# A change to a kernel

A Trainium2 kernel in Tile. Each change is traced through the code before it is run; then its result is given, and at the end why.

## The inputs

From the reference program:

~~~python
D_MODEL = 1024
BATCH = 1
SEQ = 256
DEPTH = 2
BLOCK = 128
NORM_EPS = 1e-6
SWA_WINDOW = 128
SWA_HEADS = 4
SWA_KV_HEADS = 2
SWA_HEAD_DIM = 64
CONV_WIDTH = 256
CONV_K = 3
MLA_HEADS = 4
MLA_Q_RANK = 256
MLA_KV_RANK = 128
MLA_NOPE_DIM = 64
MLA_ROPE_DIM = 32
MLA_V_DIM = 64
ROPE_THETA = 10000.0
SB_HEADS = 4
SB_HEAD_DIM = 64
GROUP_WIDTH = 256
N_GROUPS = 4
D_MIX = GROUP_WIDTH * N_GROUPS
A_Q = SWA_HEADS * SWA_HEAD_DIM
A_KV = SWA_KV_HEADS * SWA_HEAD_DIM
SB_W = SB_HEADS * SB_HEAD_DIM
IN_SIZES = (A_Q, A_KV, A_KV,
            CONV_WIDTH, CONV_WIDTH, CONV_WIDTH,
            MLA_Q_RANK, MLA_KV_RANK, MLA_ROPE_DIM,
            SB_W, SB_W, SB_W,
            D_MIX)
D_IN = int(sum(IN_SIZES))
SPLIT_IDX = [int(v) for v in np.cumsum(IN_SIZES)[:-1]]
N_META = 16
DN_HEADS = 4
DN_DK = 128
DN_DV = 128
DN_KEY = DN_HEADS * DN_DK
DN_VAL = DN_HEADS * DN_DV
CONV_W = 4
CHUNK = 64
SA_HEADS = 8
SA_DH = 64
SA_W = SA_HEADS * SA_DH
IDX_HEADS = 8
IDX_DH = 64
K_MAX = 256
def setup_inputs(seed=0):
    out = dict(first_inputs(seed))
    for name, value in second_inputs(seed + 1).items():
        if name != "x":
            out[name + "_2"] = value
    return out
def setup_inputs(seed=0):
    import zlib
    import numpy as np
    out = dict(_drawn_inputs(seed))
    spreads = {}
    factors = {'attn_sinks': 2.828,
     'conv_b': 4.582,
     'mla_q_norm': 2.947,
     'dn_norm_g_2': 8.0,
     'b_grp_2': 8.0,
     'b_rtr_2': 7.144}
    for name, (base, spread) in spreads.items():
        noise = np.random.default_rng([zlib.crc32(name.encode()), seed]).standard_normal(out[name].shape)
        drawn = base * np.exp(spread * noise) if base else spread * noise
        out[name] = __import__('jax').numpy.asarray(drawn.astype(out[name].dtype))
    for name, factor in factors.items():
        out[name] = (out[name] * factor).astype(out[name].dtype)
    return out
~~~

## The kernel

This version passes the check below. Parts that the changes do not touch are left out, as marked.

~~~python
import numpy as np
import concourse.bass as bass
import concourse.tile as tile
from concourse import mybir
F = mybir.dt.float32
FR = mybir.dt.float32r
BF = mybir.dt.bfloat16
I32 = mybir.dt.int32
AF = mybir.ActivationFunctionType
OP = mybir.AluOpType
AX = mybir.AxisListType
PSUM = bass.MemoryType.PSUM
NEG = -1.0e30
D = 1024
TM1 = 256
CAP = 64
MAIN = 64
EPS = 1e-6
WARM0 = 20
ASIDE = ({0: (0,), 1: (), 2: ()}, {1: (), 2: ()})
EARLY = (0, 0), (0, 1)
RING2 = 12, 13
FIRSTW = 3
PIECE = 512
# ... lines 25 to 27 left out
GORD = (1, 3, 2, 0)
SEQ = (1, "conv", 3, 2, 0)
PAIRS = [*range(0, 16), *range(32, 48), *range(16, 32), *range(48, 64)]
SWAP = [(i + 16) % 32 for i in range(32)]
# ... lines 32 to 43 left out
    same = (j // 64) == (i // 64)
# ... lines 45 to 53 left out
    pair = np.array(PAIRS)[np.arange(128) % 64][None, :]
# ... lines 55 to 66 left out
_C = _consts()
MASKS = ["lt", "causal_neg", "window_neg", "dn_a", "dn_l", "lev1", "lev2", "lev4", "lev8", "lev16", "lev32", "lev1t", "ident"]
FIRST = ["freq", "eps6", "one", "ident"]
# ... lines 70 to 73 left out
NFIRST = sum(_COFF[_k][1] for _k in FIRST)
CONST = np.concatenate([_C[_k] for _k in _COFF], 1)
CMASK = np.concatenate([_C[_k] for _k in MASKS], 1)
# ... lines 77 to 89 left out
TT = ((0, 16), (16, 144), (144, 272))
ALPHA = float((2.0 * 2) ** 0.25)
def _cols(w, idx):
    return w[:, idx].reshape(8, 128, len(idx)).transpose(1, 0, 2).reshape(128, -1)
# ... lines 94 to 172 left out
class K:
    def __init__(self, tc, ins, outs):
        self.tc, self.nc, self.ins, self.outs = tc, tc.nc, ins, outs
        self.flip = 0
        self.ring = 4
    def c(self, name):
        o, n = _COFF[name]
        return self.cst[:, o:o + n]
    def b(self, name):
        o = MASKS.index(name) * 128
        return self.mask[:, o:o + 128]
    def ps(self, tag="ps"):
        return self.pp.tile([128, 512], F, name=tag, tag=tag, bufs=4)
    def sb(self, pool):
        def make(shape, name, dt=F, tag=None, bufs=1):
            n = int(np.prod(shape[1:])) * (2 if dt == BF else 4) * bufs
            self.rec[tag or name] = max(n, self.rec.get(tag or name, 0))
            return pool.tile(shape, dt, name=name, tag=tag or name, bufs=bufs)
        self.rec = {}
        return make
    def evac(self, out, in_, eng=None):
        nc = self.nc
        if eng is None:
            self.flip ^= 1
            eng = "a" if self.flip else "v"
        if eng == "a":
            nc.scalar.copy(out, in_)
        else:
            nc.vector.tensor_copy(out, in_)
    def setup(self, ctx):
        nc, tc = self.nc, self.tc
        self.cp = ctx.enter_context(tc.tile_pool(name="const", bufs=1))
        self.wp = ctx.enter_context(tc.tile_pool(name="wring", bufs=1))
        self.rp = ctx.enter_context(tc.tile_pool(name="resid", bufs=1))
        x = [self.rp.tile([128, 1024], F, name=f"x{t}", tag=f"h{t + 1}") for t in range(2)]
        self.pp = ctx.enter_context(tc.tile_pool(name="psum", bufs=4, space=PSUM))
        self.cst = self.cp.tile([128, CONST.shape[1]], F, name="cst")
        self.pos_i = self.cp.tile([128, 2], I32, name="pos_i")
        self.vec1 = [self.cp.tile([128, V1N], F, name=f"vec1_{l}") for l in range(2)]
        self.vec2 = [self.cp.tile([128, V2N], F, name=f"vec2_{l}") for l in range(2)]
# ... lines 213 to 216 left out
        nc.sync.dma_start(x[1], self.ins["x"][1])
        self.small = self.sb(self.cp)
        self.h0 = self.rp.tile([128, 1024], F, name="h0", tag="h0")
        self.junk = self.cp.tile([128, 512], BF, name="junk")
        self.ident = self.c("ident")
        self.mask = self.cp.tile([128, CMASK.shape[1]], BF, name="mask")
        self.identb, self.causb, self.windb = self.b("ident"), self.b("causal_neg"), self.b("window_neg")
        self.onesb = self.cp.tile([128, 128], BF, name="onesb")
        nc.vector.memset(self.onesb, 1.0)
        self.zerob = self.cp.tile([128, 128], BF, name="zerob")
        nc.vector.memset(self.zerob, 0.0)
        self.mhalf = self.cp.tile([128, 8], F, name="mhalf")
        nc.vector.memset(self.mhalf, -0.5)
        return x
    def warm(self, n):
        p = self.ps().rearrange("p (i c) -> p i c", i=4)
        for i in range(n):
            m = self.nc.tensor.matmul(p, self.zerob, self.zerob[:, None, :].to_broadcast([128, 4, 128]), start=True, stop=True)
            self.tc.keep_in_program_order(m)
    def late(self, raw):
        nc = self.nc
        nc.sync.dma_start(self.cst[:, NFIRST:], self.ins["cst"][:, NFIRST:])
        nc.sync.dma_start(self.vec1[1], self.ins["vec1"][1])
        nc.sync.dma_start(self.h0[:16], self.ins["meta"])
        for l in range(2):
            nc.sync.dma_start(self.vec2[l], self.ins["vec2"][l])
        nc.sync.dma_start(raw, self.ins["cmask"])
        nc.vector.tensor_copy(self.mask, raw)
    def wtile(self, src, cols, k=8):
        w = self.wp.tile([128, 2048], F, name="w", tag="w", bufs=self.ring)
        self.nc.sync.dma_start(w[:, :k * cols], src)
        return w[:, :k * cols].rearrange("p (k c) -> p k c", k=k)
    def wsplit(self, sb, src, cols, k=8, tags=None, aside=0):
        nc = self.nc
        n = k * cols
        w = self.wp.tile([128, 2048], F, name="w", tag="w", bufs=self.ring)
        nc.sync.dma_start(w[:, :n], src)
        if tags:
            hi, lo = (sb([128, 2048], t, FR) for t in tags)
# ... lines 256 to 258 left out
        for a in range(0, n, step):
            b = min(a + step, n)
            nc.scalar.copy(hi[:, a:b], w[:, a:b])
            m = b if aside == 2 else a if aside else a + (b - a) * 3 // 4
            if m > a:
                nc.vector.tensor_sub(lo[:, a:m], w[:, a:m], hi[:, a:m].bitcast(F))
            if m < b:
                nc.gpsimd.tensor_sub(lo[:, m:b], w[:, m:b], hi[:, m:b].bitcast(F))
        v = lambda x: x[:, :n].rearrange("p (k c) -> p k c", k=k)
        return v(hi), v(lo)
    def act_set(self, name):
        return self.tc.keep_in_program_order(self.nc.scalar.preload_act_table_set(name)).ins
    def rsqrt(self, out, in_, scale, eps, mul=1.0):
        nc = self.nc
        nc.scalar.activation(out, in_, AF.Ln, bias=self.c(eps)[:in_.shape[0]], scale=scale)
        nc.scalar.activation(out, out, AF.Exp, scale=-0.5)
    def rope_tables1(self, tmp):
        nc = self.nc
        self.cs1 = self.cp.tile([128, 2, 2, 16], F, name="cs1")
# ... lines 278 to 300 left out
    def block1(self, x):
        with self.tc.tile_pool(name="act1", bufs=1, reuse_waits="tile") as ap:
# ... lines 303 to 320 left out
    def sums1(self, sb, x, t):
        ss = sb([128, 2], "ss", bufs=2)
        for hf in range(2):
            self.nc.scalar.activation(sb([128, 512], "junkx", BF, tag="bc"), x[t][:, hf * 512:(hf + 1) * 512], AF.Square,
                                      accum_out=ss[:, hf:hf + 1])
        return ss
    def rs1(self, sb, ss, n=128, eps=EPS):
        nc = self.nc
        b = sb([128, 1], "rsb", bufs=3)[:n]
        nc.vector.tensor_scalar(b, ss[:n, 0:1], 1.0 / D, eps, op0=OP.mult, op1=OP.add)
        rs = sb([128, 1], "rs", bufs=3)[:n]
        nc.scalar.activation(rs, ss[:n, 1:2], AF.Ln, bias=b, scale=1.0 / D)
        self.rooted = nc.scalar.activation(rs, rs, AF.Exp, scale=-0.5)
        return rs
    def scale1(self, sb, x, t, first=False):
# ... lines 336 to 363 left out
    def layer1(self, l, x, sb):
# ... lines 365 to 368 left out
        V = lambda k, i=0: vec[:, V1OFF[k] + i:V1OFF[k] + i + 1]
# ... lines 370 to 376 left out
        def unit(u):
# ... lines 378 to 389 left out
            return ready[u]
        def fm(u, half, p=None):
            w = unit(u)
            p = self.ps("mm")[:, :256] if p is None else p
            c = slice(half * 128, half * 128 + 128)
            for j, (a, b) in enumerate(((w[0], hh), (w[0], hl), (w[1], hh))):
                for k in range(8):
                    nc.tensor.matmul(p, a[:, k, c], b[:, k], start=j == 0 and k == 0, stop=j == 2 and k == 7)
            return p
        def tm(u, t, n):
            w = unit(u)
            p = self.ps("mm")[:, :n]
            s = slice(t * 128, (t + 1) * 128)
            for j, (a, b) in enumerate(((hh, w[0]), (hl, w[0]), (hh, w[1]))):
                for k in range(8):
                    nc.tensor.matmul(p, a[:, k, s], b[:, k], start=j == 0 and k == 0, stop=j == 2 and k == 7)
            return p
# ... lines 407 to 420 left out
        for i, (u, half) in enumerate(((0, 0), (0, 1), (1, 0))):
# ... lines 422 to 450 left out
        def gate(g):
            p = self.ps("mm")
            for i in range(2):
                fm(9 + g, i, p[:, i * 256:(i + 1) * 256])
                if i:
                    self.silu(sg[:, 2 * g:2 * g + 2].rearrange("p i q -> p (i q)"), p, sb([128, 512], "ge"))
                yield
            here.add(("g", g))
# ... lines 459 to 463 left out
                bc = sb([128, 256], "bc")
# ... lines 465 to 491 left out
        def wait(*names):
            while not all(n in here for n in names):
                yield
# ... lines 495 to 515 left out
        def softmax(t, ps, scale, sinks):
            P = (k4("P1") if t else k2("P0")).rearrange("p (h k) -> p h k", h=4)
# ... lines 518 to 520 left out
            nm = sb([128, 4], "nm", bufs=4)
# ... lines 522 to 566 left out
        def attend():
# ... lines 568 to 603 left out
            for i in range(2):
                H = slice(i, 4, 2)
# ... lines 606 to 642 left out
            for hp in range(2):
                H = slice(2 * hp, 2 * hp + 2)
# ... lines 645 to 672 left out
            def c_terms(h):
                r = slice(64 * (h % 2), 64 * (h % 2) + 64)
                return [(qn[r, h // 2], kn[r, h // 2]), (qr[r, h // 2], kr[r])]
# ... lines 676 to 695 left out
            def a_terms(h):
                r = slice(64 * (h // 2), 64 * (h // 2) + 64)
                return [(aq[r, h % 2], ak[r])]
# ... lines 699 to 706 left out
        def norms():
            for g in GORD:
                yield from wait(g, ("g", g))
                finish(g)
                yield
# ... lines 712 to 718 left out
        gm = self.wp.tile([128, 2048], F, name="gm", tag="w", bufs=self.ring) if l else None
        gpost = gm[:, :1024] if l else sb([128, 1024], "gpost")
        src = self.ins["npost"]
# ... lines 722 to 729 left out
                        acc[t, hf] = self.ps("mm")
# ... lines 731 to 737 left out
        def sums(t, hf, ss):
            p = acc[t, hf]
            nc.scalar.activation(self.junk, p, AF.Square, accum_out=ss[:, hf:hf + 1])
            nc.vector.tensor_mul(mx[t][:, hf * 512:(hf + 1) * 512], p, gpost[:, hf * 512:(hf + 1) * 512])
        def add(t, ss):
            rs = self.rs1(small, ss)
            for hf in range(2):
                c = slice(hf * 512, (hf + 1) * 512)
                nc.vector.scalar_tensor_tensor(x[t][:, c], mx[t][:, c], rs, x[t][:, c], op0=OP.mult, op1=OP.add)
# ... lines 747 to 765 left out
        def post():
            sums(1, 0, ssq[1])
            add(1, ssq[1])
        return post
    def silu(self, out, p, e):
        nc = self.nc
        nc.scalar.activation(e, p, AF.Exp, scale=-1.0)
        nc.scalar.activation(e, e, AF.Ln, bias=self.c("one")[:e.shape[0]])
        nc.scalar.activation(e, e, AF.Exp, scale=-1.0)
        nc.vector.tensor_mul(out, e, p)
    def rpow(self, out, in_, scale, eps):
        nc = self.nc
        n = in_.shape[0]
        nc.gpsimd.tensor_scalar(out, in_, scale, eps, op0=OP.mult, op1=OP.add)
        nc.gpsimd.tensor_tensor(out, out, self.mhalf[:n, :in_.shape[1]], op=OP.pow)
    def rows(self, dst, l, name):
        src = self.ins["rows2"]
        off = src.offset + (l * 4 + ROWS2.index(name)) * 1024
        self.nc.scalar.dma_start(dst, bass.AP(tensor=src.tensor, offset=off, ap=[[0, 128], [512, 2], [1, 512]]))
        return [dst[:, 0], dst[:, 1]]
    def turned(self, h, tiles):
        res = {}
        for t in tiles:
            n = TT[t][1] - TT[t][0]
            for q in range(2):
                p = res[t, q] = self.ps()
                for c in range(4):
                    self.nc.tensor.transpose(p[:, c * 128:c * 128 + n], h[t][:n, (4 * q + c) * 128:(4 * q + c + 1) * 128],
                                             self.ident[:n, :n])
        return res
    def transposed(self, dst, h, tiles, lo=None, eng=None, got=None):
        nc = self.nc
        for (t, q), p in (got or self.turned(h, tiles)).items():
            a, b = TT[t]
            v = p.rearrange("p (c n) -> p c n", c=4)[:, :, :b - a]
            o = dst[:, 4 * q:4 * q + 4, a:b]
            if lo is None:
                self.evac(o, v, eng)
            else:
                nc.scalar.copy(o, v)
                nc.vector.tensor_sub(lo[:, 4 * q:4 * q + 4, a:b], v, o.bitcast(F))
    def spreads(self, u, s, n, between=None):
        nc = self.nc
        nm, q = s[:n, 2:3], s[:, 3:5]
        nc.vector.tensor_scalar(nm, s[:n, 0:1], s[:n, 1:2], -1.0 / D, op0=OP.add, op1=OP.mult)
        for hf in range(2):
            nc.scalar.activation(self.junk[:n], u[hf][:n], AF.Square, bias=nm, accum_out=q[:n, hf:hf + 1])
        if between:
            between(nm)
        return nm, self.rs1(self.small, q, n, 1e-5)
    def layernorm(self, items, g, b):
        nc = self.nc
        todo = []
        def scale(o, v, n, nm, aside):
            for hf in range(2):
                if hf not in aside:
                    nc.vector.scalar_tensor_tensor(o[hf], v[hf], nm, g[hf][:n], op0=OP.add, op1=OP.mult)
        for out, u, s, n, spread, aside in items:
            v, o = [x[:n] for x in u], [out[:n, hf * 512:(hf + 1) * 512] for hf in range(2)]
            nm, rs = spread or self.spreads(u, s, n, lambda nm: scale(o, v, n, nm, aside))
            for hf in aside:
                nb = s[:n, 5:6]
                nc.gpsimd.tensor_mul(nb, nm, rs)
                nc.scalar.activation(v[hf], v[hf], AF.Identity, bias=nb, scale=rs)
                nc.gpsimd.tensor_mul(v[hf], v[hf], g[hf][:n])
                nc.gpsimd.tensor_add(o[hf], v[hf], b[hf][:n])
            todo.append((v, o, n, nm, rs, aside, spread))
        for v, o, n, nm, rs, aside, spread in todo:
            if spread:
                scale(o, v, n, nm, aside)
            for hf in range(2):
                if hf not in aside:
                    self.normed = nc.vector.scalar_tensor_tensor(o[hf], o[hf], rs, b[hf][:n], op0=OP.mult, op1=OP.add)
    def block2(self, l, h):
        from contextlib import ExitStack
        last = l == 1
        with ExitStack() as ctx:
            ap = ctx.enter_context(self.tc.tile_pool(name=f"act2_{l}", bufs=1, reuse_waits="tile"))
            h1 = self.attn2(l, h, ap, last)
        with ExitStack() as ctx:
            ap = ctx.enter_context(self.tc.tile_pool(name=f"moe_{l}", bufs=1, reuse_waits="tile"))
            post = self.moe(l, h1, ap, last)
        post()
        return h1
    def attn2(self, l, h, ap, last):
        nc = self.nc
        sb = self.sb(ap)
        for tag, w, bufs in (("d2", 512, 16), ("d2m", 64, 10), ("s272", 275, 12), ("P", 432, 2), ("PT", 384, 2), ("sv", 1536, 1),
                             ("bias1", 136, 1), ("bias2", 136, 1), ("ki", 272, 1), ("misc", 272, 1), ("sml", 48, 1), ("ex", 36, 1),
                             ("m8", 8, 4), ("whi0", 2048, 1), ("wlo0", 2048, 1), ("hh", 2176, 1),
                             ("yh", 1088, 1), ("oh", 1088, 1), ("ol", 1088, 1), ("qi", 1088, 1), ("whi1", 2048, 1),
                             ("wlo1", 2048, 1), ("hl", 2176, 1), ("zo", 2176, 1), ("skq", 2176, 1), ("qkv", 3264, 1)):
            sb([128, w], tag, bufs=bufs)
        vec = self.vec2[l]
        V = lambda k, i=0, n=1: vec[:, V2OFF[k] + i:V2OFF[k] + i + n]
        self.lg = self.cp.tile([128, 3, 36], F, name="lg", tag="lg", bufs=1)
        if not last:
            nc.gpsimd.memset(self.lg[:, 0], 0.0)
        hh, hl = sb([128, 8, 272], "hh", FR), sb([128, 8, 272], "hl", FR)
        s272 = lambda nm, n=128, w=272: sb([n, w], nm, tag="s272", bufs=12)
        L4 = lambda nm, n=128: sb([128, 4, n], nm, tag="d2" if n == 128 else "d2m", bufs=16 if n == 128 else 10)
        big = lambda nm, tag, dt=F: sb([128, 4, 272], nm, dt, tag=tag)
        secs = ["iq", "dk", "dq", "dv", "dz", "sk", "sq", "sv"]
        units = [("misc", 0)] + [(n, g) for n in ("dk", "dq", "dv", "dz", "iq", "sk", "sq", "sv") for g in range(2)]
        units += [("wo", g) for g in range(4)]
        ready = {}
        def unit(name, g):
            i = units.index((name, g))
            for n, k in units[:min(i + 2, len(units))]:
                if (n, k) not in ready:
                    j = units.index((n, k))
                    if n == "misc":
                        src, cols = self.ins["w2misc"][l], 80
                    elif n == "wo":
                        src, cols = self.ins["w2out"][l, k], 256
                    else:
                        src, cols = self.ins["w2in"][l, 2 * secs.index(n) + k], 256
                    tags = ("hh", "hl") if (n, k) == ("wo", 2) else (f"whi{(j - j // 20) % 2}", f"wlo{(j - j // 20) % 2}")
                    ready[n, k] = self.wsplit(sb, src, cols, tags=tags, aside=EARLY[l][j] if j < 2 else 0)
            return ready[name, g]
        def proj(p, name, i):
            w = unit(name, i // 2)
            c = slice((i % 2) * 128, (i % 2) * 128 + (80 if name == "misc" else 128))
            for j, (a, x) in enumerate(((w[0], hh), (w[0], hl), (w[1], hh))):
                for k in range(8):
                    nc.tensor.matmul(p, a[:, k, c], x[:, k], start=j == 0 and k == 0, stop=j == 2 and k == 7)
        def fm(name, i):
            p = self.ps("mm")[:, :272]
            proj(p, name, i)
            return p
# ... lines 896 to 902 left out
        p = self.ps("mm")
        proj(p[:80, :272], "misc", 0)
        misc = sb([128, 272], "misc")
        gts = s272("gts")
        self.evac(gts[64:80], p[64:80, :272], "v")
        self.evac(misc[:64], p[:64, :272], "v")
# ... lines 909 to 925 left out
        nc.scalar.activation(ga, ga, AF.Exp, scale=-1.0)
# ... lines 927 to 932 left out
        def decays():
            p = self.ps()
            for i, m in enumerate(("tri_in", "blk", "top", "bot")):
                w = self.c(m) if i < 2 else self.c(m).to_broadcast([128, 128])
                if i < 2:
                    nc.tensor.matmul(p[:16, 4 * i:4 * i + 4], w[:16, :16], gg[:16, 0], start=True, stop=True)
                nc.tensor.matmul(p[:, 8 + 8 * i:16 + 8 * i], w, gg[:, 1:3].rearrange("p t h -> p (t h)"), start=True, stop=True)
            nc.vector.tensor_copy(gc[:16, 0].rearrange("p a h -> p (a h)"), p[:16, 0:8])
            nc.vector.tensor_copy(gc[:, 1:3], p[:, 8:24].rearrange("p (a t h) -> p t a h", a=2, t=2))
            nc.scalar.activation(egl, p[:, 24:40].rearrange("p (c t h) -> p t c h", c=2, t=2), AF.Exp)
        wr = sb([128, 8, 36], "wr")
        nc.scalar.dma_start(wr.rearrange("p k c -> p (k c)"), self.ins["wr"][l])
        qkv = sb([128, 12, 272], "qkv")
        late = []
        pss = self.ps()
        def squares(i):
            c = (4, 5, 6, 7, 0, 1, 2, 3)[i]
            sq = s272("sqk")
            nc.scalar.activation(sq, qkv[:, c], AF.Square)
            for t, (a, b) in enumerate(TT):
                nc.tensor.matmul(pss[:b - a, t * 8 + c:t * 8 + c + 1], sq[:, a:b], self.c("one"), start=True, stop=True)
        for n, (name, c0) in enumerate((("dk", 4), ("dq", 0), ("dv", 8))):
            for i in range(4):
# ... lines 956 to 960 left out
                self.evac(x[:, 3:], fm(name, i), "a")
                acc = s272("cacc")
                nc.vector.tensor_scalar(acc, x[:, 3:], V("cw", 4 * c + 3), None, op0=OP.mult)
                for k in range(3):
                    nc.vector.scalar_tensor_tensor(acc, x[:, k:k + 272], V("cw", 4 * c + k), acc, op0=OP.mult, op1=OP.add)
                late.append((c, acc))
                if c == 6:
                    decays()
                    self.act_set("silu_and_others")
                if n or c >= 6:
                    for d, v in late:
                        nc.scalar.activation(qkv[:, d], v, AF.Silu)
                    late.clear()
        zo = sb([128, 8, 272], "zo")
# ... lines 975 to 977 left out
        exps = self.act_set("natural_log_exp_and_others")
        hv = lambda x, n: x.rearrange("p (h c) -> p h c", h=4)[:, :, :n]
        q0 = 16 if last else 0
        nq = 272 - q0
        def delta():
# ... lines 983 to 994 left out
            nc.vector.tensor_sub(nb, lnk, gc[:, :, 0])
            ex = sb([128, 3, 3, 4], "ex")
            nc.scalar.activation(ex[:, :, 0], row[:, 1], AF.Exp)
            nc.vector.tensor_add(ex[:, :, 1], nb, gc[:, :, 1])
            nc.vector.tensor_scalar(ex[:, :, 2], nlb, -1.0, None, op0=OP.mult)
            nc.scalar.activation(ex[:, :, 1:3], ex[:, :, 1:3], AF.Exp)
            nc.vector.tensor_scalar(ex[:, :, 0], ex[:, :, 0], -1.0, None, op0=OP.mult)
            yield
            dn = {}
            def tile_(t):
                a, b = TT[t]
                n = b - a
                l4 = lambda nm, w=n: L4(nm, w)
                bc = lambda m: self.b(m)[:n, None, :n].to_broadcast([n, 4, n])
                pe = []
                for r in range(2):
                    px = self.ps()
                    for hd in range(4):
                        nc.tensor.matmul(px[:, hd * 128:hd * 128 + n], row[:n, r, t, hd:hd + 1].to_broadcast([n, 128]),
                                         self.ident[:n, :n], start=hd == 0, stop=hd == 3)
                    pe.append(px)
                p1, p2 = pe
                E = l4("dE")
                nc.scalar.activation(E[:, :, :n], hv(p1, n), AF.Exp)
                qd = l4("qd")
                nc.gpsimd.tensor_mul(qd[:, :, :n], qkv[:, 0:4, a:b], E[:, :, :n])
                DA, DL = l4("DA"), l4("DL")
                nc.vector.tensor_add(DL[:n, :, :n], hv(p2, n)[:n], bc("dn_l"))
                nc.vector.tensor_add(DA[:n, :, :n], hv(p1, n)[:n], bc("dn_a"))
                for X in (DL, DA):
                    for hd in range(4):
                        nc.scalar.activation(X[:n, hd, :n], X[:n, hd, :n], AF.Exp, bias=nb[:n, t, hd:hd + 1])
                yield
                pk = self.ps()
                for hd in range(4):
                    nc.tensor.matmul(pk[:n, hd * 128:hd * 128 + n], qkv[:, 4 + hd, a:b], qkv[:, 4 + hd, a:b], start=hd == 0, stop=hd == 3)
                AT, LT = DA, DL
                nc.vector.tensor_mul(LT[:n, :, :n], hv(pk, n)[:n], DL[:n, :, :n])
                yield
                pl = self.ps()
                for hd in range(4):
                    nc.tensor.transpose(pl[:n, hd * 128:hd * 128 + n], LT[:n, hd, :n], self.ident[:n, :n])
                X, XT = l4("dX"), l4("dXT")
                nc.vector.tensor_mul(X[:n, :, :n], hv(pl, n)[:n], bc("lev1"))
                nc.vector.tensor_add(X[:n, :, :n], X[:n, :, :n], bc("ident"))
                nc.gpsimd.tensor_mul(XT[:n, :, :n], LT[:n, :, :n], bc("lev1t"))
                nc.gpsimd.tensor_add(XT[:n, :, :n], XT[:n, :, :n], bc("ident"))
                yield
                pq = self.ps()
                for hd in range(4):
                    nc.tensor.matmul(pq[:n, hd * 128:hd * 128 + n], qkv[:, 4 + hd, a:b], qkv[:, hd, a:b], start=hd == 0, stop=hd == 3)
                nc.vector.tensor_mul(AT[:n, :, :n], hv(pq, n)[:n], DA[:n, :, :n])
                top = 32 if t else 8
                s = 2
                while s <= top:
                    pm = self.ps()
                    for hd in range(4):
                        nc.tensor.matmul(pm[:n, hd * 128:hd * 128 + n], LT[:n, hd, :n], X[:n, hd, :n], start=hd == 0, stop=hd == 3)
                    M = l4("dM")
                    nc.vector.tensor_mul(M[:n, :, :n], hv(pm, n)[:n], bc(f"lev{s}"))
                    yield
                    if s < top:
                        py = self.ps()
                        X2 = l4("dX")
                        for hd in range(4):
                            nc.tensor.matmul(py[:n, hd * 128:hd * 128 + n], XT[:n, hd, :n], M[:n, hd, :n], start=hd == 0, stop=hd == 3)
                        nc.vector.tensor_add(X2[:n, :, :n], hv(py, n)[:n], X[:n, :, :n])
                        X = X2
                    px = self.ps()
                    XT2 = l4("dXT")
                    for hd in range(4):
                        nc.tensor.matmul(px[:n, hd * 128:hd * 128 + n], M[:n, hd, :n], XT[:n, hd, :n], start=hd == 0, stop=hd == 3)
                    nc.vector.tensor_add(XT2[:n, :, :n], hv(px, n)[:n], XT[:n, :, :n])
                    XT = XT2
                    s *= 2
                    yield
                pk2, pv2 = self.ps(), self.ps()
                for hd in range(4):
                    nc.tensor.transpose(pk2[:n, hd * 128:(hd + 1) * 128], qkv[:, 4 + hd, a:b], self.ident)
                for hd in range(4):
                    nc.tensor.transpose(pv2[:n, hd * 128:(hd + 1) * 128], qkv[:, 8 + hd, a:b], self.ident)
                kbe, kd, vb = l4("kbe", 128), l4("kd", 128), l4("vb", 128)
                for hd in range(4):
                    c = slice(hd * 128, (hd + 1) * 128)
                    nc.scalar.activation(kbe[:n, hd], pk2[:n, c], AF.Copy, scale=ex[:n, t, 0, hd:hd + 1])
                    nc.vector.tensor_scalar(kd[:n, hd], pk2[:n, c], ex[:n, t, 1, hd:hd + 1], None, op0=OP.mult)
                    nc.scalar.activation(vb[:n, hd], pv2[:n, c], AF.Copy, scale=ex[:n, t, 2, hd:hd + 1])
                yield
                wT = None
                if t:
                    pw = self.ps()
                    for hd in range(4):
                        nc.tensor.matmul(pw[:, hd * 128:hd * 128 + n], kbe[:n, hd], XT[:n, hd, :n], start=hd == 0, stop=hd == 3)
                    wT = l4("wT")
                    self.evac(wT[:, :, :n], hv(pw, n))
                dn[t] = (qd, AT, XT, vb, kd, wT)
                yield
            live = [tile_(0), tile_(1), tile_(2)]
            while live:
                for g in list(live):
                    try:
                        next(g)
                    except StopIteration:
                        live.remove(g)
                yield
            S = None
            for t, (a, b) in enumerate(TT):
                n = b - a
                qd, AT, XT, vb, kd, wT = dn[t]
                pv, po = self.ps(), self.ps()
                for hd in range(4):
                    nc.tensor.matmul(pv[:n, hd * 128:(hd + 1) * 128], XT[:n, hd, :n], vb[:n, hd], start=hd == 0, stop=t == 0 and hd == 3)
                vn = L4("vn")
                for c in range(2 if t else 1):
                    r = slice(64 * c, 64 * c + 64) if t else slice(0, 16)
                    if t:
                        for hd in range(4):
                            nc.tensor.matmul(pv[r, hd * 128:(hd + 1) * 128], wT[:, hd, r], S[:, hd], start=False, stop=hd == 3)
                    self.evac(vn[r].rearrange("p h d -> p (h d)"), pv[r], "a")
                    if t:
                        for hd in range(4):
                            nc.tensor.matmul(po[:, hd * 128 + 64 * c:hd * 128 + 64 * c + 64], S[:, hd], qd[:, hd, r],
                                             start=c == 0 and hd == 0, stop=False)
                    yield
                    if not (t == 2 and c == 1):
                        pS = self.ps()
                        for hd in range(4):
                            nc.tensor.matmul(pS[:, hd * 128:(hd + 1) * 128], kd[r, hd], vn[r, hd], start=hd == 0, stop=hd == 3)
                        S2 = L4("S")
                        if S is None:
                            self.evac(S2.rearrange("p h d -> p (h d)"), pS)
                        else:
# ... lines 1127 to 1129 left out
                        S = S2
                        yield
                if t or not last:
                    for hd in range(4):
                        nc.tensor.matmul(po[:, hd * 128:hd * 128 + n], vn[:n, hd], AT[:n, hd, :n], start=t == 0 and hd == 0, stop=hd == 3)
                    self.evac(oT[:, :, a:b], hv(po, n))
                yield
            for hd in range(4):
                s2 = s272("so")
                nc.scalar.activation(s2[:, q0:], oT[:, hd, q0:], AF.Square)
                p = self.ps()
# ... lines 1141 to 1150 left out
        def select():
            rcos, rsin = self.c("rcos"), self.c("rsin")
            def rope(dst, p):
                raw = s272("raw")
                self.evac(raw, p, "a")
                t = s272("rt")
                nc.vector.stream_shuffle(t, raw, SWAP)
                nc.vector.tensor_mul(t, t, rsin)
                nc.gpsimd.tensor_mul(raw, raw, rcos)
                nc.vector.tensor_add(dst, raw, t)
# ... lines 1161 to 1177 left out
                    p = self.ps("mm")
# ... lines 1179 to 1190 left out
            skq = sb([128, 8, 272], "skq")
# ... lines 1192 to 1218 left out
            svt = sb([128, 3, 512], "sv")
            sv = [svt[:, t] for t in range(3)]
            for t, (a, b) in enumerate(TT):
                p = self.ps("mm")
# ... lines 1223 to 1230 left out
            OFF = {0: 416, 1: 0, 2: 144}
            Pm = {}
            def probs(hd):
                hp, r = hd // 2, slice(64 * (hd % 2), 64 * (hd % 2) + 64)
                P = sb([128, 432], "P", bufs=2)
# ... lines 1236 to 1241 left out
                    p = self.ps("mm")
# ... lines 1243 to 1256 left out
            P = probs(0)
            for hd in range(8):
# ... lines 1259 to 1264 left out
                pt = self.ps("mm")
# ... lines 1266 to 1268 left out
                if hd % 2:
                    pm = self.ps("mm")
# ... lines 1271 to 1273 left out
                    PM = s272("PM", 32)
                    self.evac(PM[:, q0:], pm[:32, q0:272])
                PT = sb([128, 384], "PT", bufs=2)
# ... lines 1277 to 1288 left out
                P = nxt
# ... lines 1290 to 1306 left out
        def early():
            for t in order:
                acc[0, t] = self.ps()
                yield from out(0, t, (0,))
# ... lines 1311 to 1333 left out
        def logits(t):
            a, b = TT[t]
            self.transposed(hT, h, [t], eng="a")
            yield
            p = self.ps()
            for k in range(8):
                nc.tensor.matmul(p[:b - a, :36], hT[:, k, a:b], wr[:, k], start=k == 0, stop=k == 7)
            nc.vector.tensor_add(self.lg[:b - a, t], p[:b - a, :36], V("brt", 0, 36)[:b - a])
            yield
# ... lines 1343 to 1348 left out
                    acc[hf, t] = self.ps("mm")
# ... lines 1350 to 1364 left out
    def moe(self, l, h, ap, last):
        nc = self.nc
        sb = self.sb(ap)
        tiles = (1, 2) if last else (0, 1, 2)
        T = len(tiles)
# ... lines 1370 to 1372 left out
        def wunit(src, cols, k):
            u = seq[0]
            seq[0] += 1
            u -= FIRSTW
            if u >= 0 and u % (nr + self.ring) < nr:
                w = sb([128, 2048], f"w2r{u % (nr + self.ring)}")
            else:
                w = self.wp.tile([128, 2048], F, name="w", tag="w", bufs=self.ring)
            self.tc.keep_in_program_order(nc.sync.dma_start(w, src))
            return w.rearrange("p (k c) -> p k c", k=k)
# ... lines 1383 to 1399 left out
        S = lambda nm, n=None, dt=F: sb([128, T] + ([n] if n else []), nm, dt)
        wide = lambda x, n: x[:, :, None].to_broadcast([128, T, n])
        def first_max(x, n, m, at, hot):
            nc.vector.tensor_reduce(m, x, axis=AX.X, op=OP.max)
            c = S(f"rcand{n}", n)
            nc.vector.tensor_tensor(c, x, m[:, :, None].to_broadcast([128, T, n]), op=OP.is_equal)
            nc.vector.scalar_tensor_tensor(c, c, -64.0, iota(n), op0=OP.mult, op1=OP.add)
            nc.vector.tensor_reduce(at, c, axis=AX.X, op=OP.min)
            nc.vector.tensor_tensor(hot, c, at[:, :, None].to_broadcast([128, T, n]), op=OP.is_equal)
# ... lines 1409 to 1416 left out
        mk, at = S("rmk", 2), S("rat", 2)
# ... lines 1418 to 1452 left out
        nc.vector.scalar_tensor_tensor(code, wide(ga, 2), 8.0, at, op0=OP.mult, op1=OP.add)
# ... lines 1454 to 1464 left out
        def onehot(g):
            OH = {}
            for t in order:
                n = rows[t]
                OH[t] = sb([n, 4, CAP], f"OH{t}", FR)
                nc.vector.tensor_tensor(OH[t], self.c("i64")[:n, None, :].to_broadcast([n, 4, CAP]),
                                        rkm[t][:n, 4 * g:4 * g + 4, None].to_broadcast([n, 4, CAP]), op=OP.is_equal)
            return OH
# ... lines 1473 to 1479 left out
        R = sb([128, 4, 272], "rowsR")
        def spread():
            for r in range(4):
                p = self.ps()
                for j, t in enumerate(tiles):
                    a, b = TT[t]
                    n = b - a
                    src = (code if r < 2 else gate)[:n, j, r % 2:r % 2 + 1]
                    nc.tensor.matmul(p[:, a:b], src.to_broadcast([n, 128]), self.ident[:n, :n], start=j == 0, stop=j == T - 1)
                self.evac(R[:, r, q0:], p[:, q0:272])
# ... lines 1490 to 1515 left out
        def load13(i):
            return [[wunit(self.ins["w13"][l, 2 * i + s, :, q * 2048:(q + 1) * 2048], 512, 4) for q in range(2)]
                    for s in range(2)]
        def load2(i):
            return [wunit(self.ins["w2e"][l, 2 * i + s], 1024, 2) for s in range(2)]
        for g in range(8):
            OH = onehot(g) if g else OH0
# ... lines 1523 to 1534 left out
                ph = self.ps("mm")
# ... lines 1536 to 1555 left out
            def turn(hid):
                p = self.ps()
                for f in range(2):
                    nc.tensor.transpose(p[:, f * 128:(f + 1) * 128], hid[:, f * 128:(f + 1) * 128], self.ident)
                hidT = sb([128, 2, 128], "hidT", bufs=2)
                self.evac(hidT.rearrange("p f c -> p (f c)"), p[:, :256], "a")
                return hidT
# ... lines 1563 to 1568 left out
                    p = self.ps("mm")
# ... lines 1570 to 1586 left out
            if g == 7:
                gb = self.wp.tile([128, 2, 1024], F, name="gb", tag="w", bufs=self.ring)
# ... lines 1589 to 1597 left out
        def post():
            self.layernorm([(acc[t], halves(acc[t]), sums[t], TT[t][1] - TT[t][0], spread2[t], ASIDE[l][t]) for t in order],
                           halves(gb[:, 0]), halves(gb[:, 1]))
        return post
    def count(self, sb, lengths):
        nc = self.nc
        mxc = sb([128, 1], "mxc")
        nc.vector.tensor_reduce(mxc, lengths, axis=AX.X, op=OP.max)
        self.rounds = (272 - MAIN + CAP - 1) // CAP
        cmp = sb([128, 5], "cmp")
        for r in range(self.rounds):
            nc.vector.tensor_scalar(cmp[:, r:r + 1], mxc, float(MAIN + CAP * r), None, op0=OP.is_gt)
        nr = sb([128, 1], "nr")
        nc.vector.tensor_reduce(nr, cmp[:, :self.rounds], axis=AX.X, op=OP.add)
        self.nri = sb([128, 1], "nri", I32)
        nc.vector.tensor_copy(self.nri, nr)
    def overflow(self, l, tiles, sb, rkm, rows, R, part, acc, q0, sums):
# ... lines 1615 to 1620 left out
        with tc.For_i(0, nrv, 1):
            nc.vector.tensor_scalar(base, base, float(CAP), None, op0=OP.add)
            nc.vector.memset(ef, -1.0)
            with tc.For_i(0, 32, 1) as e:
                w13 = []
                for q in range(2):
                    w = self.wp.tile([128, 2048], F, name="w", tag="w", bufs=self.ring)
# ... lines 1628 to 1633 left out
                OH = {}
# ... lines 1635 to 1661 left out
                ph = self.ps("mm")
# ... lines 1663 to 1665 left out
                w = self.wp.tile([128, 2048], F, name="w", tag="w", bufs=self.ring)
# ... lines 1667 to 1676 left out
                    p = self.ps("mm")
# ... lines 1678 to 1705 left out
def kernel(**inputs):
    import concourse.bacc as bacc
    from concourse.bass_utils import run_bass_kernel_spmd
    arrays = {**host1(inputs), **host2(inputs)}
    nc = bacc.Bacc("TRN2", target_bir_lowering=False, num_devices=1, dynamic_dma_scratch_size=1024)
    ins = {n: nc.dram_tensor(n, a.shape, mybir.dt.from_np(a.dtype), kind="ExternalInput").ap() for n, a in arrays.items()}
    out = nc.dram_tensor("out", (2, 128, D), F, kind="ExternalOutput").ap()
    with tile.TileContext(nc) as tc:
        program(tc, ins, out)
    r = run_bass_kernel_spmd(nc, [arrays], core_ids=[0])
    return r.results[0]["out"].reshape(1, 256, D)
~~~

## The check

Each version is built for the chip and then run in the instruction-level simulator with its race detector on. The run must end, and the outputs must be finite and agree with the reference within bounds. A version can fail by a data race, a semaphore race, a deadlock, NaN or inf, wrong values, a read of memory that it has not written, or a refusal by the build. The simulator fills memory that was never written with NaN and refuses most reads of bytes that still belong to an earlier tile. Tile gives a tile its slot at its first write; tiles of one tag take their slots in the order in which the code first writes them, while other ready work may be reordered; a deadlock over slots is found when the kernel is built.

## Change 1, to the kernel above

~~~diff
--- before.py
+++ after.py
@@ -221,6 +221,8 @@
         self.ident = self.c("ident")
         self.mask = self.cp.tile([128, CMASK.shape[1]], BF, name="mask")
         self.identb, self.causb, self.windb = self.b("ident"), self.b("causal_neg"), self.b("window_neg")
+        self.diag = self.cp.tile([128, 8, 64], BF, name="diag")
+        self.icomp = self.cp.tile([128, 64], F, name="icomp")
         self.onesb = self.cp.tile([128, 128], BF, name="onesb")
         nc.vector.memset(self.onesb, 1.0)
         self.zerob = self.cp.tile([128, 128], BF, name="zerob")
@@ -242,6 +244,9 @@
             nc.sync.dma_start(self.vec2[l], self.ins["vec2"][l])
         nc.sync.dma_start(raw, self.ins["cmask"])
         nc.vector.tensor_copy(self.mask, raw)
+        m = self.mask.rearrange("p (m c) -> p m c", c=128)[:, MASKS.index("lev1"):]
+        nc.gpsimd.tensor_add(self.diag, m[:, :, :64], m[:, :, 64:])
+        nc.gpsimd.tensor_add(self.icomp, self.ident[:, :64], self.ident[:, 64:])
     def wtile(self, src, cols, k=8):
         w = self.wp.tile([128, 2048], F, name="w", tag="w", bufs=self.ring)
         self.nc.sync.dma_start(w[:, :k * cols], src)
@@ -850,7 +855,7 @@
     def attn2(self, l, h, ap, last):
         nc = self.nc
         sb = self.sb(ap)
-        for tag, w, bufs in (("d2", 512, 16), ("d2m", 64, 10), ("s272", 275, 12), ("P", 432, 2), ("PT", 384, 2), ("sv", 1536, 1),
+        for tag, w, bufs in (("d2", 512, 11), ("d4", 1024, 3), ("d2m", 64, 10), ("s272", 275, 12), ("P", 432, 2), ("PT", 384, 2), ("sv", 1536, 1),
                              ("bias1", 136, 1), ("bias2", 136, 1), ("ki", 272, 1), ("misc", 272, 1), ("sml", 48, 1), ("ex", 36, 1),
                              ("m8", 8, 4), ("whi0", 2048, 1), ("wlo0", 2048, 1), ("hh", 2176, 1),
                              ("yh", 1088, 1), ("oh", 1088, 1), ("ol", 1088, 1), ("qi", 1088, 1), ("whi1", 2048, 1),
@@ -863,7 +868,7 @@
             nc.gpsimd.memset(self.lg[:, 0], 0.0)
         hh, hl = sb([128, 8, 272], "hh", FR), sb([128, 8, 272], "hl", FR)
         s272 = lambda nm, n=128, w=272: sb([n, w], nm, tag="s272", bufs=12)
-        L4 = lambda nm, n=128: sb([128, 4, n], nm, tag="d2" if n == 128 else "d2m", bufs=16 if n == 128 else 10)
+        L4 = lambda nm, n=128: sb([128, 4, n], nm, tag="d2" if n == 128 else "d2m", bufs=11 if n == 128 else 10)
         big = lambda nm, tag, dt=F: sb([128, 4, 272], nm, dt, tag=tag)
         secs = ["iq", "dk", "dq", "dv", "dz", "sk", "sq", "sv"]
         units = [("misc", 0)] + [(n, g) for n in ("dk", "dq", "dv", "dz", "iq", "sk", "sq", "sv") for g in range(2)]
@@ -1001,7 +1006,18 @@
             nc.vector.tensor_scalar(ex[:, :, 0], ex[:, :, 0], -1.0, None, op0=OP.mult)
             yield
             dn = {}
-            def tile_(t):
+            full = lambda nm: sb([128, 2, 4, 128], nm, tag="d4", bufs=3)
+            Lf, Xf, Mf = full("Lf"), full("Xf"), full("Mf")
+            nc.gpsimd.memset(Xf, 0.0)
+            nc.gpsimd.memset(Mf, 0.0)
+            half = lambda nm: sb([128, 2, 4, 64], nm, tag="d2", bufs=11)
+            cm = lambda m: self.diag[:, m, None, :].to_broadcast([128, 8, 64])
+            flat = lambda x: x.rearrange("p t h c -> p (t h) c")
+            ch = [slice(64 * c, 64 * c + 64) for c in range(2)]
+            def spread(dst, src):
+                nc.scalar.copy(flat(dst)[ch[0], :, ch[0]], flat(src)[ch[0]])
+                nc.gpsimd.tensor_copy(flat(dst)[ch[1], :, ch[1]], flat(src)[ch[1]])
+            def front(t):
                 a, b = TT[t]
                 n = b - a
                 l4 = lambda nm, w=n: L4(nm, w)
@@ -1018,7 +1034,7 @@
                 nc.scalar.activation(E[:, :, :n], hv(p1, n), AF.Exp)
                 qd = l4("qd")
                 nc.gpsimd.tensor_mul(qd[:, :, :n], qkv[:, 0:4, a:b], E[:, :, :n])
-                DA, DL = l4("DA"), l4("DL")
+                DA, DL = l4("DA"), Lf[:, t - 1] if t else l4("DL")
                 nc.vector.tensor_add(DL[:n, :, :n], hv(p2, n)[:n], bc("dn_l"))
                 nc.vector.tensor_add(DA[:n, :, :n], hv(p1, n)[:n], bc("dn_a"))
                 for X in (DL, DA):
@@ -1028,9 +1044,19 @@
                 pk = self.ps()
                 for hd in range(4):
                     nc.tensor.matmul(pk[:n, hd * 128:hd * 128 + n], qkv[:, 4 + hd, a:b], qkv[:, 4 + hd, a:b], start=hd == 0, stop=hd == 3)
-                AT, LT = DA, DL
-                nc.vector.tensor_mul(LT[:n, :, :n], hv(pk, n)[:n], DL[:n, :, :n])
-                yield
+                nc.vector.tensor_mul(DL[:n, :, :n], hv(pk, n)[:n], DL[:n, :, :n])
+                yield
+                pq = self.ps()
+                for hd in range(4):
+                    nc.tensor.matmul(pq[:n, hd * 128:hd * 128 + n], qkv[:, 4 + hd, a:b], qkv[:, hd, a:b], start=hd == 0, stop=hd == 3)
+                nc.vector.tensor_mul(DA[:n, :, :n], hv(pq, n)[:n], DA[:n, :, :n])
+                dn[t] = [qd, DA, DL]
+                yield
+            def inverse0():
+                n = 16
+                l4 = lambda nm: L4(nm, n)
+                bc = lambda m: self.b(m)[:n, None, :n].to_broadcast([n, 4, n])
+                LT = dn[0][2]
                 pl = self.ps()
                 for hd in range(4):
                     nc.tensor.transpose(pl[:n, hd * 128:hd * 128 + n], LT[:n, hd, :n], self.ident[:n, :n])
@@ -1040,20 +1066,15 @@
                 nc.gpsimd.tensor_mul(XT[:n, :, :n], LT[:n, :, :n], bc("lev1t"))
                 nc.gpsimd.tensor_add(XT[:n, :, :n], XT[:n, :, :n], bc("ident"))
                 yield
-                pq = self.ps()
-                for hd in range(4):
-                    nc.tensor.matmul(pq[:n, hd * 128:hd * 128 + n], qkv[:, 4 + hd, a:b], qkv[:, hd, a:b], start=hd == 0, stop=hd == 3)
-                nc.vector.tensor_mul(AT[:n, :, :n], hv(pq, n)[:n], DA[:n, :, :n])
-                top = 32 if t else 8
                 s = 2
-                while s <= top:
+                while s <= 8:
                     pm = self.ps()
                     for hd in range(4):
                         nc.tensor.matmul(pm[:n, hd * 128:hd * 128 + n], LT[:n, hd, :n], X[:n, hd, :n], start=hd == 0, stop=hd == 3)
                     M = l4("dM")
                     nc.vector.tensor_mul(M[:n, :, :n], hv(pm, n)[:n], bc(f"lev{s}"))
                     yield
-                    if s < top:
+                    if s < 8:
                         py = self.ps()
                         X2 = l4("dX")
                         for hd in range(4):
@@ -1068,6 +1089,49 @@
                     XT = XT2
                     s *= 2
                     yield
+                dn[0].append(XT)
+            def inverse():
+                def products(a, b):
+                    p = self.ps()
+                    for i in range(8):
+                        nc.tensor.matmul(p[:, i * 64:i * 64 + 64], flat(a)[:, i], b if b is ic else flat(b)[:, i],
+                                         start=i == 0, stop=i == 7)
+                    return p.rearrange("p (i c) -> p i c", i=8)
+                ic = self.icomp
+                pl = products(Lf, ic)
+                X, XT = half("dX"), half("dXT")
+                nc.vector.tensor_mul(flat(X), pl, cm(0))
+                nc.vector.tensor_add(flat(X), flat(X), cm(7))
+                for r in ch:
+                    nc.gpsimd.tensor_mul(flat(XT)[r], flat(Lf)[r, :, r], self.diag[r, 6, None, :].to_broadcast([64, 8, 64]))
+                nc.gpsimd.tensor_add(flat(XT), flat(XT), cm(7))
+                spread(Xf, XT)
+                yield
+                for lev in range(1, 6):
+                    pm = products(Lf, X)
+                    M = half("dM")
+                    nc.vector.tensor_mul(flat(M), pm, cm(lev))
+                    spread(Mf, M)
+                    yield
+                    if lev < 5:
+                        py = products(Xf, M)
+                        X2 = half("dX")
+                        nc.vector.tensor_add(flat(X2), py, flat(X))
+                        X = X2
+                        yield
+                    px = products(Mf, XT)
+                    XT2 = half("dXT")
+                    nc.vector.tensor_add(flat(XT2), px, flat(XT))
+                    XT = XT2
+                    spread(Xf, XT)
+                    yield
+                for t in (1, 2):
+                    dn[t].append(Xf[:, t - 1])
+            def back(t):
+                a, b = TT[t]
+                n = b - a
+                qd, AT, _, XT = dn[t]
+                l4 = lambda nm, w=n: L4(nm, w)
                 pk2, pv2 = self.ps(), self.ps()
                 for hd in range(4):
                     nc.tensor.transpose(pk2[:n, hd * 128:(hd + 1) * 128], qkv[:, 4 + hd, a:b], self.ident)
@@ -1089,14 +1153,14 @@
                     self.evac(wT[:, :, :n], hv(pw, n))
                 dn[t] = (qd, AT, XT, vb, kd, wT)
                 yield
-            live = [tile_(0), tile_(1), tile_(2)]
-            while live:
-                for g in list(live):
-                    try:
-                        next(g)
-                    except StopIteration:
-                        live.remove(g)
-                yield
+            for live in ([front(0), front(1), front(2)], [inverse0(), inverse()], [back(0), back(1), back(2)]):
+                while live:
+                    for g in list(live):
+                        try:
+                            next(g)
+                        except StopIteration:
+                            live.remove(g)
+                    yield
             S = None
             for t, (a, b) in enumerate(TT):
                 n = b - a
~~~

### Trace

1. The diff, in order.
   - `setup`: new const tiles `diag` [128,8,64] bf16 (1024 bytes a partition) and `icomp` [128,64] fp32 (256 bytes).
   - `late`: two gpsimd adds fill them from `self.mask` and `ident`.
   - Tag table: `d2` goes from 16 to 11 slots of 2048 bytes; `d4` appears with 3 slots of 4096.
   - `L4` uses `bufs=11`.
   - `delta`: `Lf`, `Xf`, `Mf` on `d4`, with two memsets; `half` tiles on `d2`; helper `spread`.
   - `tile_` is split into `front`, `inverse0`, `inverse` and `back`; AT is now formed in `front`.
   - The driver runs three phases in turn.

2. Do the mask indices match? `MASKS.index("lev1")` is 5 of 13, leaving eight: lev1, lev2, lev4, lev8, lev16, lev32, lev1t, ident. So `cm(0)` is lev1, `cm(lev)` for 1..5 is lev2..lev32, index 6 is lev1t and 7 is ident. `tensor_copy(self.mask, raw)` is traced before the add, and `ident` is in the `FIRST` part of the constants. The load of that part is in left-out lines, as is `_consts`, so mask contents beyond `same = (j // 64) == (i // 64)` cannot be checked. The gpsimd operands are all SBUF.

3. Space: constants +1280 bytes, `d2` 32768 to 22528, `d4` +12288. Net growth is 3328 bytes in attn2. The sizes of `cst` and the `vec` tiles are not visible, so the total cannot be formed.

4. Is any part of the `d4` tiles read unwritten? `front(1)` and `front(2)` write all of `Lf[:, 0]` and `Lf[:, 1]` (n = 128). `Xf` and `Mf` are zeroed whole, then `spread` writes only the diagonal blocks: partitions 0..63 with columns 0..63, and 64..127 with 64..127. Off-diagonal blocks stay zero. Three tiles sit in three slots, so none is recycled.

5. PSUM in `products`: eight outputs of 64 columns are 512 fp32, one bank. Only `i == 0` starts; its clear leaves the bank's bits unset, and the other seven write disjoint columns and overwrite. This matches the accumulation rule in the Trainium skill's page on PSUM. Both matmul operands are fp32 in SBUF.

6. Is the compact algebra sound? `products(Lf, ic)` puts L[j,p] + L[j+64,p] at (p, j), which is the transpose folded to 64 columns when cross-block entries vanish. `products(Lf, X)` keeps K = 128 with block-diagonal `Lf`, giving each block its own product. `Xf` holds XT at the time of `products(Xf, M)` and is respread after `XT2`. At level 5 the last `spread` leaves the final XT for `back`. No wrong term shows.

7. Now the `d2` slots. Who holds them after `front`? For t = 0, n is 16, so E, qd, DA and DL are on `d2m`. For t = 1 and 2, E, qd and DA are on `d2`; E dies after qd. Four remain: qd1, qd2, DA1, DA2. All four are read in the final scan (`S[:, hd], qd[...]` and `vn[:n, hd], AT[...]`), so none can go early.

8. Does `inverse` fit? X and XT make 6, M 7, X2 8, and the old X is released once `X2` is written. XT2 replaces XT likewise. The peak stays under 11, and after the last spread none of these halves is live. The final inverse is in `d4`. This phase closes with 4 slots held.

9. `back`, first round. `kbe, kd, vb = l4("kbe", 128), ...` are on `d2` for all three t, t = 0 included. kbe0 has no reader, since `if t:` guards its matmul, so it frees at once. Counts: 4 + kd0, vb0 = 6; + kbe1, kd1, vb1 = 9; + kbe2, kd2 = 11; vb2 is the twelfth. Does this block already? The `pw` matmuls for t = 1 read only kbe1 and `Xf` and write PSUM. The t = 1 banks pk2 and pv2 can drain, leaving room for pw1, so ready work may pull those matmuls forward and free kbe1. vb2 gets its slot.

10. Second round: pw2 releases kbe2 and wT1 takes that slot. Held: qd1, qd2, DA1, DA2, kd0, vb0, kd1, vb1, kd2, vb2, wT1 = 11. wT2 needs one. vb0 is read only by the t = 0 `pv` matmul with XT0, which can run ahead: its `ps` bank can come from the drained ones. So vb0 goes and wT2 is placed.

11. Next `d2` tile in code order: `vn = L4("vn")` for t = 0, first written by `self.evac(vn[r]...)`. Held now: qd1, qd2, DA1, DA2, kd0, kd1, kd2, vb1, vb2, wT1, wT2. That is exactly 11 of 11. Which can be released without vn0?
   - kd0 is read by `kd[r, hd], vn[r, hd]`, so it needs vn0.
   - wT1, wT2, qd1 and qd2 are read against `S`, first made from kd0 and vn0.
   - DA1, DA2, kd1 and kd2 are read with vn1 and vn2, which come after vn0 in the tag.
   - vb1 and vb2 are read by the `pv` matmuls of t = 1 and 2.

12. Can the t = 1 `pv` matmul be hoisted, as vb0's reader was? Its bank is a `ps` tile. Between pv0 and pv1 in that tag the code first writes the t = 0 `pS`, whose matmul reads vn0. In layer 0 `po` of t = 0 also reads vn0. Tiles of one tag are first written in code order, so pv1 cannot be written before pS0, and pS0 waits for vn0. The cycle is vn0, slot, vb1, pv1, pS0, vn0. The other `d2` holders lie on the same chain.

13. Does the old count agree? There XT1 and XT2 were also on `d2`: six tiles for each of two t make 12, plus kd0 and vb0 = 14, plus vn0 and S0 = 16, the old number. Moving two XT tiles out permits 14, or somewhat fewer through early release of vb0, but vn0 alone needs a twelfth. The reduction to 11 goes below that.

14. Remaining places: the driver still yields between steps, so other generators interleave. Any hidden `d2` user could only hold more slots. `d2m` carries the same t = 0 tiles as before except for order, and 10 slots suffice.

15. Weighing: the algebra, masks, bank use and initialisation hold on the printed lines. The one fault is the slot cycle at vn0, independent of timing, since every holder written earlier in tag order has its last reader behind vn0. A space refusal is possible but cannot be shown. The forecast is a deadlock over `d2` slots found when the kernel is built.

Verdict before the run: it deadlocks (chance of passing: 7 in 100).

### Result

The version deadlocked.

~~~text
DeadlockException: Deadlock detected!
Tile gb_5875 (needed by I-5876, InstDMACopy from kernel.py::789) is waiting for a slot of tag 'skq' of pool 'act2_0' (bufs=1); all of that tag's slots are held by skq_4712.
Tile vn_4987 (needed by I-4988, InstTensorCopy from kernel.py::199) is waiting for a slot of tag 'd2' of pool 'act2_0' (bufs=11); all of that tag's slots are held by DA_4207, DA_4232, kd_4820, kd_4845, kd_4870, qd_4205, qd_4230, vb_4846, vb_4871, wT_4934, wT_4941.
Tile whi1_5961 (needed by I-5963, InstTensorCopy from kernel.py::266) is waiting for a slot of tag 'whi1' (without tag= or offset=, a tile's tag is its name) of pool 'act2_0' (bufs=1); all of that tag's slots are held by whi1_5312.
Tile PT_5616 (needed by I-5617, InstTensorCopy from kernel.py::199) is waiting for a slot of tag 'PT' (without tag= or offset=, a tile's tag is its name) of pool 'act2_0' (bufs=2); all of that tag's slots are held by PT_5512, PT_5567.
Tile mm_5688 (needed by I-5689, InstMatmult from kernel.py::1308) is waiting for a slot of tag 'mm' (without tag= or offset=, a tile's tag is its name) of pool 'psum' (bufs=4); all of that tag's slots are held by mm_5561, mm_5612, mm_5664, mm_5668.
If the tiles on a line above must be live at the same time, raise bufs= for their tag or give some of them another tag.
  line 1777, in kernel: with tile.TileContext(nc) as tc:
~~~

## Trying a fix

Steps 11 and 12 found it: vn_4987 is the tile waiting on `d2`, and the eleven listed holders, qd, DA, kd, vb and wT_4934, wT_4941, match their count. A repair must keep wT off `d2`; `Mf`, dead after `inverse`, has room for both at no cost in space.

~~~diff
--- before.py
+++ after.py
@@ -1150,5 +1150,5 @@
                     for hd in range(4):
                         nc.tensor.matmul(pw[:, hd * 128:hd * 128 + n], kbe[:n, hd], XT[:n, hd, :n], start=hd == 0, stop=hd == 3)
-                    wT = l4("wT")
+                    wT = Mf[:, t - 1]
                     self.evac(wT[:, :, :n], hv(pw, n))
                 dn[t] = (qd, AT, XT, vb, kd, wT)
~~~

Without wT1 and wT2, nine `d2` tiles stand before vn0, ten if vb0 remains, so vn0 fits. S0 follows the release of vb0 and at most makes eleven; S1 also fits. `Mf` has its last earlier reader in `px`, and wT fills all 128 columns. Space is unchanged. The other waits in the message are likely downstream of vn0; left-out lines and values never yet run remain the main risk. Chance of passing: 80 in 100.

The patched version passed the check.

The pass confirms that taking two tiles off `d2` breaks the cycle and that the other waits went with it; no chip ran the patched version. The patch cures the fault for the check and keeps the compact inverse and the 11 slots. "must keep wT off `d2`" is too strong: a larger `bufs` or another tile moved could also serve, space allowing. Dropping `kbe` of t = 0, which has no reader, would not break this cycle: it is not among the eleven holders.

## Why change 1 failed

The rule is from the check's statement: tiles of one tag are first written in code order, and each needs a slot. A slot cannot be freed for the waiting write if the last reader of its tile itself waits for that write, directly or through other tiles and the order of their tags. A reader that only stands later in the code may still be pulled forward, as in steps 9 and 10. Before the change, the 16 slots covered the 16 tiles that step 13 counts, with none of them released early. `Mf` already holds its slot, so writing wT there allocates nothing; its last reader precedes.

On a chip. The build stops while the instructions are being ordered, so no program exists and nothing reaches a chip.

The trace in hindsight. Steps 11 and 12 decided it, and they hold. Recounted: net space is 1280 - 10240 + 12288 = 3328 bytes, and the old demand is 12 + 2 + 2 = 16.

Steps 9 and 10 rested on ready work being pulled forward; the message bears this out, since no `kbe` and only two `vb` remain. Step 2 rested on the left-out `_consts`, and step 3 could form no total. The patched version keeps the masks, the block algebra and the space, so these doubts close for the check.

To carry over. When a change lowers `bufs` of a tag, or alters how many of its tiles live at once, list the tiles still live at each first write in that tag. If they fill the tag, test whether the last use of at least one of them, including any PSUM tile it needs in tag order, can run before that write. If none can, the build finds a deadlock.
